# A change to a kernel

A Trainium2 kernel in Tile. Each change is traced through the code before it is run; then its result is given, and at the end why.

## The inputs

From the reference program:

~~~python
D_MODEL = 2048
BATCH = 1
SEQ = 512
DEPTH = 2
EPS = 1e-6
GLA_HEADS = 4
GLA_DK = D_MODEL // 16
GLA_DV = D_MODEL // 8
GLA_LOWRANK = 16
GLA_TAU = 16.0
GLA_CHUNK = 64
FOX_HEADS = 8
FOX_DH = D_MODEL // 16
FOX_W = FOX_HEADS * FOX_DH
FOX_BLOCK = 128
S5_WIDTH = D_MODEL
S5_GROUP_CH = 16
S5_GROUPS = S5_WIDTH // S5_GROUP_CH
S5_STATE = 64
N_EVEN = (DEPTH + 1) // 2
N_ODD = DEPTH // 2
AB_SIZES = (GLA_HEADS * GLA_DK, GLA_HEADS * GLA_DK, GLA_HEADS * GLA_DV, GLA_LOWRANK, GLA_HEADS * GLA_DV,
            FOX_W, FOX_W, FOX_W, FOX_HEADS, FOX_W)
AB_IN = sum(AB_SIZES)
MIX_W = GLA_HEADS * GLA_DV + FOX_W
D_MIX = D_MODEL
SSD_WIDTH = D_MIX // 2
SSD_HEAD_DIM = 64
SSD_HEADS = SSD_WIDTH // SSD_HEAD_DIM
SSD_GROUPS = 2
SSD_STATE = 128
SSD_CONV = 4
SSD_CHUNK = 128
SSD_CONV_DIM = SSD_WIDTH + 2 * SSD_GROUPS * SSD_STATE
CFM_WIDTH = D_MIX // 4
CFM_KERNEL = 31
ATT_WIDTH = D_MIX // 4
ATT_HEAD_DIM = 64
ATT_V_DIM = 2 * ATT_HEAD_DIM
ATT_HEADS = ATT_WIDTH // ATT_V_DIM
def setup_inputs(seed=0):
    out = dict(first_inputs(seed))
    for name, value in second_inputs(seed + 1).items():
        if name != "x":
            out[name + "_2"] = value
    return out
def setup_inputs(seed=0):
    import zlib
    import numpy as np
    out = dict(_drawn_inputs(seed))
    spreads = {}
    factors = {'ab_norm_g': 5.294,
     'gla_alpha_b': 8.0,
     'gla_head_g': 8.0,
     'fox_f_b': 4.839,
     'c_norm_g': 8.0,
     's5_lambda_re': 8.0,
     's5_lambda_im': 4.259,
     's5_log_step': 4.439,
     's5_b_re': 5.997,
     's5_b_im': 6.022,
     's5_c_re': 6.051,
     's5_c_im': 6.004,
     'glu_b': 8.0,
     'final_norm_g': 4.75,
     'norm_w_2': 3.55,
     'ssd_conv_b_2': 4.32,
     'ssd_norm_w_2': 6.207,
     'cfm_conv_b_2': 8.0,
     'cfm_ln_w_2': 8.0,
     'cfm_ln_b_2': 8.0,
     'att_q_norm_w_2': 8.0,
     'att_k_norm_w_2': 8.0,
     'att_lambda_q1_2': 8.0,
     'att_lambda_k1_2': 8.0,
     'att_lambda_q2_2': 4.272,
     'att_lambda_k2_2': 3.241,
     'att_subln_w_2': 8.0}
    for name, (base, spread) in spreads.items():
        noise = np.random.default_rng([zlib.crc32(name.encode()), seed]).standard_normal(out[name].shape)
        drawn = base * np.exp(spread * noise) if base else spread * noise
        out[name] = __import__('jax').numpy.asarray(drawn.astype(out[name].dtype))
    for name, factor in factors.items():
        out[name] = (out[name] * factor).astype(out[name].dtype)
    return out
~~~

## The kernel

This version passes the check below. Parts that the changes do not touch are left out, as marked.

~~~python
import math
from contextlib import ExitStack
import numpy as np
import concourse.bass as bass
import concourse.tile as tile
from concourse import mybir
F32 = mybir.dt.float32
F32R = mybir.dt.float32r
BF16 = mybir.dt.bfloat16
I32 = mybir.dt.int32
U8 = mybir.dt.uint8
AF = mybir.ActivationFunctionType
ALU = mybir.AluOpType
AX = mybir.AxisListType
D = 2048
S = 512
KT = 16
NC4 = 4
EPS = 1e-6
KQ = 4
RATES = {"prep": 1.15, "gla": 2.0, "fox": 2.0, "s5": 4.0, "norm": 1.687, "ssd": 1.479,
# ... lines 22 to 28 stand in the diff
LOG1P = [1.0, -0.49999997, 0.33333162, -0.24996647, 0.19965568, -0.16454108,
         0.13430125, -0.10131047, 0.06408779, -0.03023201, 0.00910598, -0.00128514]
def host_constants():
    out = {}
    out["c_ident"] = np.eye(128, dtype=np.float32)
    i = np.arange(128)
    levels = []
    for s in (1, 2, 4, 8, 16, 32, 64):
        same = (i[:, None] // (2 * s)) == (i[None, :] // (2 * s))
        even = (i[:, None] // s) % 2 == 0
        odd = (i[None, :] // s) % 2 == 1
        levels.append(same & even & odd)
# ... lines 41 to 55 left out
class Kern:
    def __init__(self, ctx, tc, I, O):
        self.ctx, self.tc, self.nc = ctx, tc, tc.nc
        self.I, self.O = I, O
# ... lines 60 to 63 left out
        self.xo_p = P("xo", 19)
        self.mx_p = P("mx", 4)
        self.hl_p = P("hl", 17)
        self.ev_p = P("ev", 4)
        self.wraw_p = P("wraw", 4)
        self.whl_p = P("whl", 3)
        self.tmp_p = P("tmp", 8)
        self.sm_p = P("sm", 4)
        self.pp = P("pp", 4, space=bass.MemoryType.PSUM)
# ... lines 73 to 77 left out
        self.unit_i = 0
# ... lines 79 to 89 left out
        nc, I = self.nc, self.I
# ... lines 91 to 96 left out
    def nm(self, s):
        self.n += 1
        return f"{s}{self.n}"
    def ev(self, shape=(128, 512), dt=F32):
        return self.ev_p.tile(list(shape), dt, tag="ev", name=self.nm("ev"))
    def tmp(self, shape=(128, 512), dt=F32, tag="t"):
        return self.tmp_p.tile(list(shape), dt, tag=tag, name=self.nm(tag))
    def small(self, shape, dt=F32, tag=None, bufs=None):
        tag = tag or f"s{shape[-1]}"
        return self.sm_p.tile(list(shape), dt, tag=tag, name=self.nm(tag),
                              bufs=bufs or (2 if tag in ("gst", "al4", "rm16", "rs16", "rt16", "selr") else 4))
    def xo(self, shape=(128, 512), dt=F32):
        return self.xo_p.tile(list(shape), dt, tag="xo", name=self.nm("xo"))
    def mx(self, shape=(128, 512), dt=F32):
        return self.mx_p.tile(list(shape), dt, tag="mx", name=self.nm("mx"))
    def axp(self, shape=(128, 512)):
        return self.ax.tile(list(shape), F32, tag="ax", name=self.nm("ax"))
    def ones_col(self, v):
        if v not in self.onesn:
            t = self.const.tile([128, 1], F32, name=self.nm("oc"))
# ... lines 117 to 119 left out
    def columns(self, items):
        nc = self.nc
        raw = self.tmp([128, 128])
        views, n = [], 0
        for src, scale in items:
            m = src.shape[0] // 128
            nc.sync.dma_start(out=raw[n:n + m, :], in_=src.rearrange("(k p) -> k p", p=128))
            views.append((n, m, scale))
            n += m
        ps = self.axp((128, 128))
        nc.tensor.transpose(ps[:, 0:n], raw[0:n, :], self.ident[0:n, 0:n])
        t = self.par.tile([128, n], F32, name=self.nm("col"))
        nc.vector.tensor_copy(out=t, in_=ps[:, 0:n])
        for n0, m, scale in views:
# ... lines 134 to 136 left out
        return [t[:, n0:n0 + m] for n0, m, _ in views]
    def newton_rsqrt(self, m, shape):
        nc = self.nc
        y = self.small(shape, tag=f"rs{shape[-1]}")
# ... lines 141 to 145 left out
        for _ in range(3):
# ... lines 147 to 150 left out
    def chunk_sums(self, out, x):
        for c in range(NC4):
            cs = slice(c * 128, (c + 1) * 128)
            self.nc.vector.tensor_tensor_scan(out=out[:, cs], data0=self.ones128[0:x.shape[0], :], data1=x[:, cs],
                                              initial=0.0, op0=ALU.mult, op1=ALU.add)
    def rs_columns(self, acc, n, eps=EPS):
        nc = self.nc
        ps = self.axp((128, 4))
        for c in range(NC4):
            nc.tensor.matmul(ps[:, c:c + 1], acc[:, c * 128:(c + 1) * 128], self.ones_col(1.0), start=True, stop=True)
# ... lines 161 to 163 left out
    def bcast_rows(self, col):
        nc = self.nc
        ps = self.axp()
# ... lines 167 to 169 left out
        nc.vector.tensor_tensor(out=lo, in0=col, in1=hi.bitcast(F32), op=ALU.subtract)
        for i, part in enumerate((hi.bitcast(F32), lo)):
# ... lines 172 to 176 left out
    def unit(self, W, k0, c0, n=UC):
        if (k0, c0) in self.ahead:
            return self.ahead.pop((k0, c0))
        with self.tc.high_priority():
            return self.unit_(W, k0, c0, n)
    def unit_(self, W, k0, c0, n):
        nc = self.nc
        raw = self.wraw_p.tile([128, KQ, UC], F32, tag="raw", name=self.nm("raw"))
        nc.sync.dma_start(out=raw[:, :, :n],
                          in_=W[k0 * 128:(k0 + KQ) * 128, c0:c0 + n].rearrange("(k p) c -> p k c", p=128))
        hl = self.whl_p.tile([128, 2, KQ, UC], F32R, tag="whl", name=self.nm("whl"))
        nc.scalar.copy(out=hl[:, 0, :, :n], in_=raw[:, :, :n])
        eng = nc.gpsimd if self.unit_i % 4 == 3 else nc.vector
        self.unit_i += 1
        eng.tensor_tensor(out=hl[:, 1, :, :n], in0=raw[:, :, :n],
                          in1=hl[:, 0, :, :n].bitcast(F32), op=ALU.subtract)
        return hl
    def job_fm(self, W, c0, X, evac, order=(0, 1, 2, 3)):
        nc = self.nc
        ps = [self.pp.tile([128, 512], F32, tag="pp", name=self.nm("pp")) for _ in range(2)]
        for qi, kq in enumerate(order):
            hl = self.unit(W, kq * KQ, c0)
            for j in range(KQ):
                k = kq * KQ + j
                first, last = qi + j == 0, qi == len(order) - 1 and j == KQ - 1
                x = X(k)
                for m in range(2):
                    wh = hl[:, 0, j, m * 128:(m + 1) * 128]
                    wl = hl[:, 1, j, m * 128:(m + 1) * 128]
                    nc.tensor.matmul(ps[m], wh, x[:, 0, :], start=first, stop=False)
                    nc.tensor.matmul(ps[m], wh, x[:, 1, :], start=False, stop=False)
                    nc.tensor.matmul(ps[m], wl, x[:, 0, :], start=False, stop=last)
            self.mix()
# ... lines 210 to 236 stand in the diff
        if scale is None:
            nc.scalar.copy(out=hl[:, 0, :], in_=t)
            nc.vector.tensor_tensor(out=hl[:, 1, :], in0=t, in1=hl[:, 0, :].bitcast(F32), op=ALU.subtract)
        else:
            nc.scalar.activation(out=hl[:, 0, :], in_=t, func=AF.Copy, scale=scale)
            nc.vector.scalar_tensor_tensor(out=hl[:, 1, :], in0=t, scalar=scale, in1=hl[:, 0, :].bitcast(F32),
                                           op0=ALU.mult, op1=ALU.subtract)
        return hl
    def splitter(self, tiles, scale=None):
        made = {}
        def X(k):
# ... lines 248 to 251 left out
        return X
    def add_mixer(self, gen, rate, lane=0):
        self.lanes[lane].append([gen, rate, 0.0])
    def mix(self):
        for lane in self.lanes:
            if lane:
                m = lane[0]
                m[2] += m[1]
                while m[2] >= 1:
                    m[2] -= 1
                    try:
                        next(m[0])
                    except StopIteration:
                        lane.pop(0)
                        break
# ... lines 267 to 277 left out
    def square_acc(self, k, t, scale=None, name="acc"):
# ... lines 279 to 289 left out
    def load_x(self, resid, W):
# ... lines 291 to 293 left out
        raw = []
        for c in range(8):
            if c < 4 and c % 2 == 0:
                pair = self.whl_p.tile([128, 2, KQ, UC], F32, tag="whl", name=self.nm("xr"))
            t = pair[:, c % 2] if c < 4 else self.wraw_p.tile([128, KQ, UC], F32, tag="raw", name=self.nm("xr"))
            nc.sync.dma_start(out=t, in_=self.I["x"][0, :, c * 256:(c + 1) * 256].rearrange("(t p) c -> p t c", p=128))
            raw.append(t)
            if c == 0:
                g_col, = self.columns([(self.I["ab_norm_g"][0], None)])
            if c in AHEAD:
                k0 = AHEAD[c]
                self.ahead[k0, 0] = self.unit(W, k0, 0)
        for k in range(KT):
            ps = self.axp()
            for t in range(NC4):
                nc.tensor.transpose(ps[:, t * 128:(t + 1) * 128], raw[k // 2][:, t, k % 2 * 128:(k % 2 + 1) * 128],
                                    self.ident)
            self.XH[k] = self.split(ps, g_col[:, k:k + 1])
            xt = self.xo()
            nc.vector.tensor_copy(out=xt, in_=ps)
            self.XT.append(xt)
            self.out_tile(k, xt)
        I = self.I
        n = ("head", "alpha", "c", "glu", "final", ("d", 0), ("d", 1))
        self.cols = dict(zip(n, self.columns([
            (I["gla_head_g"][0], 0.5), (I["gla_alpha_b"][0], None), (I["c_norm_g"][0], None), (I["glu_b"][0], 0.5),
            (I["final_norm_g"], None), (I["norm_w_2"][0], None), (I["norm_w_2"][1], None)])))
    def rs_pair(self):
        col = self.rs_columns(self.acc, D)
        rc = self.par.tile([128, 4], F32, tag="rscol", name=self.nm("rscol"))
        self.nc.vector.tensor_copy(out=rc, in_=col)
        ps = self.bcast_rows(col)
        row = self.par.tile([128, 512], F32, tag="rsrow", name=self.nm("rsrow"))
        self.nc.scalar.copy(out=row, in_=ps)
        return rc, row
# ... lines 329 to 343 stand in the diff
        self.next_resid = next_resid
        new = []
        for c in range(0, KT, 2):
            rt = [self.ev() for _ in range(2)]
            for m in range(2):
                nc.sync.dma_start(out=rt[m], in_=resid_dram[c + m])
            def evac(m, ps, c=c, rt=rt):
                k = c + m
                r = rt[m]
                xt = self.xo()
                if order == "same":
                    nc.vector.tensor_tensor(out=xt, in0=ps, in1=r, op=ALU.add)
                elif order == "to_uj":
                    v = lambda t: t.rearrange("p (j u) -> p u j", u=4)
                    nc.vector.tensor_tensor(out=xt.rearrange("p (u j) -> p u j", u=4), in0=v(ps), in1=v(r),
                                            op=ALU.add)
                else:
                    v = lambda t: t.rearrange("p (u j) -> p u j", u=4)
                    nc.vector.tensor_tensor(out=xt.rearrange("p (j u) -> p u j", u=4), in0=v(ps), in1=v(r),
                                            op=ALU.add)
                new.append(xt)
                self.out_tile(k, xt)
            self.job_fm(W, c * 128, X, evac, k_order)
        self.XT = new
    def out_tile(self, k, xt):
# ... lines 369 to 375 left out
        elif kind == "tm":
            ps = self.axp()
            for t in range(NC4):
                nc.tensor.transpose(ps[:, t * 128:(t + 1) * 128], xt[:, t * 128:(t + 1) * 128], self.ident)
            r = self.ev([128, 4, 128])
            nc.scalar.copy(out=r.rearrange("p t c -> p (t c)"), in_=ps)
# ... lines 382 to 386 left out
    def gate_mul(self, ps, o, rsrow):
        nc = self.nc
        g = self.ev()
        nc.vector.tensor_tensor(out=g, in0=ps, in1=rsrow, op=ALU.mult)
        th = self.ev()
        nc.scalar.activation(out=th, in_=g, func=AF.Tanh, scale=0.5)
        s = self.ev()
# ... lines 394 to 406 left out
    def layer_ab(self, resid, next_resid, order="to_uj", back=None):
        nc, I = self.nc, self.I
        W = I["ab_w_in"][0]
        OQ, OK, OV, OLR, OG, FQ, FK, FV, FF, FG = 0, 512, 1024, 2048, 2064, 3088, 4112, 5136, 6160, 6168
        hg, ab_b = self.cols["head"], self.cols["alpha"]
        a_up = self.xo([16, 512])
# ... lines 413 to 421 left out
        rscol, rsrow = self.rs_pair()
        X = lambda k: self.XH[k]
        O = [None] * 16
        qk = {}
        vt = {}
        dk_scale = 128 ** -0.5
        def ev_qk(which, tag, h0, scale):
            def evac(m, ps):
                t = self.xo()
                if scale is None:
                    nc.vector.tensor_tensor(out=t, in0=ps, in1=rsrow, op=ALU.mult)
                else:
                    nc.vector.scalar_tensor_tensor(out=t, in0=ps, scalar=scale, in1=rsrow,
                                                   op0=ALU.mult, op1=ALU.mult)
                qk[which, h0 + m] = t
# ... lines 437 to 443 stand in the diff
        def small_cols():
            raw = self.tmp([128, KT, 24], tag="t")
            nc.sync.dma_start(out=raw[:, :, 0:16], in_=W[:, OLR:OLR + 16].rearrange("(k p) c -> p k c", p=128))
            nc.sync.dma_start(out=raw[:, :, 16:24], in_=W[:, FF:FF + 8].rearrange("(k p) c -> p k c", p=128))
            st = self.whl_p.tile([128, KT, 104], F32R, tag="whl", name=self.nm("smst"))
            nc.vector.memset(st.rearrange("p k c -> p (k c)").bitcast(F32), 0.0)
            for s0, n, d0 in ((0, 16, 0), (16, 8, 32)):
                nc.scalar.copy(out=st[:, :, d0:d0 + n], in_=raw[:, :, s0:s0 + n])
                nc.vector.tensor_tensor(out=st[:, :, 64 + d0:64 + d0 + n], in0=raw[:, :, s0:s0 + n],
                                        in1=st[:, :, d0:d0 + n].bitcast(F32), op=ALU.subtract)
            ps = self.axp()
            for k in range(KT):
                x = X(k)
                for i in range(2):
                    nc.tensor.matmul(ps[0:104, :], st[:, k, :], x[:, i, :], start=(k == 0 and i == 0),
                                     stop=(k == KT - 1 and i == 1))
            lo = self.tmp([40, 512], tag="t")
            nc.scalar.copy(out=lo, in_=ps[64:104, :])
            sm = self.tmp([40, 512], tag="t")
            nc.vector.tensor_tensor(out=sm, in0=ps[0:40, :], in1=lo, op=ALU.add)
            sc = self.xo([40, 512])
            nc.vector.tensor_tensor(out=sc, in0=sm, in1=rsrow[0:40, :], op=ALU.mult)
            return sc
        def log_sig(z, out):
            l1 = self.log1p_exp_neg_abs(z)
            nc.vector.scalar_tensor_tensor(out=out, in0=z, scalar=0.0, in1=l1, op0=ALU.min, op1=ALU.subtract)
        def fox_c(sc):
# ... lines 471 to 483 left out
            nc.vector.scalar_tensor_tensor(out=lf, in0=zz, scalar=0.0, in1=a, op0=ALU.min, op1=ALU.subtract)
# ... lines 485 to 487 left out
            nc.vector.tensor_tensor_scan(out=c, data0=ones, data1=lf, initial=0.0, op0=ALU.mult,
                                         op1=ALU.subtract)
            hl = self.xo([40, 512], F32R)
            nc.vector.memset(hl.bitcast(F32), 0.0)
            nc.vector.tensor_copy(out=hl[32:40, :], in_=c)
            lo = self.tmp([40, 512], tag="t")
            nc.vector.tensor_tensor(out=lo[32:40, :], in0=c, in1=hl[32:40, :].bitcast(F32), op=ALU.subtract)
            nc.scalar.copy(out=hl[0:8, :], in_=lo[32:40, :])
            return hl
# ... lines 497 to 507 left out
        def gla_head(sc, h):
            q, k, v = qk["gq", h], qk["gk", h], vt["g", h]
# ... lines 510 to 518 left out
            for c in range(NC4):
                cs = slice(c * 128, (c + 1) * 128)
                nc.tensor.matmul(ps[:, cs], k[:, cs], q[:, cs], start=True, stop=True)
# ... lines 522 to 525 left out
            for li, s in enumerate((1, 2, 4, 8, 16, 32, 64)):
# ... lines 527 to 530 left out
                nc.vector.tensor_tensor(out=v3(e)[:, :, 0:s], in0=r, in1=v3(b)[:, :, 0:s], op=ALU.subtract)
                nc.vector.tensor_tensor(out=v3(e)[:, :, s:], in0=v3(b)[:, :, s:], in1=r, op=ALU.subtract)
# ... lines 533 to 540 left out
                for c in range(NC4):
                    cs = slice(c * 128, (c + 1) * 128)
                    nc.tensor.matmul(ps[:, c * 64:(c + 1) * 64], G[:, cs], odd(G[:, cs]), start=True, stop=True)
# ... lines 544 to 552 left out
            nc.vector.tensor_tensor(out=c3(ke), in0=c3(b)[:, :, 127:128].to_broadcast([128, 4, 128]),
                                    in1=c3(b), op=ALU.subtract)
# ... lines 555 to 560 left out
            for c in range(3):
                cs = slice(c * 128, (c + 1) * 128)
                nc.tensor.transpose(ps[:, cs], ke[:, cs], self.ident)
            kt = self.tmp(tag="t")
            nc.scalar.copy(out=kt[:, 0:384], in_=ps[:, 0:384])
            yield
            po = [self.axp(), self.axp()]
            st = None
            for c in range(NC4):
                cs = slice(c * 128, (c + 1) * 128)
                for half in range(2):
                    nc.tensor.matmul(po[half][:, cs], v[c][:, half * 128:(half + 1) * 128], at[:, cs],
                                     start=True, stop=(c == 0))
                    if c > 0:
                        nc.tensor.matmul(po[half][:, cs], st[:, half * 128:(half + 1) * 128], qe[:, cs],
                                         start=False, stop=True)
                if c < 3:
                    pS = self.axp()
                    nc.tensor.matmul(pS[:, 0:256], kt[:, cs], v[c], start=True, stop=True)
                    ns = self.small([128, 256], tag="gst")
                    if c == 0:
                        nc.scalar.copy(out=ns, in_=pS[:, 0:256])
                    else:
                        nc.vector.scalar_tensor_tensor(out=ns, in0=st, scalar=el[:, c:c + 1], in1=pS[:, 0:256],
                                                       op0=ALU.mult, op1=ALU.add)
                    st = ns
                yield
            sq = [self.tmp(tag="t") for _ in range(2)]
            for half in range(2):
                nc.scalar.activation(out=sq[half], in_=po[half], func=AF.Square)
                o = (q, k)[half]
                nc.scalar.activation(out=o, in_=po[half], func=AF.Copy,
# ... lines 593 to 601 left out
        def fox_head(h, lfhl):
            q, k, v = qk["fq", h], qk["fk", h], vt["f", h]
            po = None
            for qb in range(NC4):
                n = (qb + 1) * 128
                ps = self.axp()
                qs = slice(qb * 128, n)
# ... lines 609 to 619 left out
            nc.scalar.copy(out=q, in_=po)
# ... lines 621 to 628 left out
        with ExitStack() as st:
            sc = lfhl = None
            for job in AB_ORDER.split():
                kind, p = job[0], int(job[1:])
                if kind == "G":
                    self.job_fm(W, OQ + p * 256, X, ev_qk("gq", "q", 2 * p, dk_scale))
                    self.job_fm(W, OK + p * 256, X, ev_qk("gk", "k", 2 * p, None))
                    if sc is None:
                        levr = self.wraw_p.tile([128, 7, 128], F32, tag="raw", name=self.nm("levr"))
                        nc.sync.dma_start(out=levr, in_=I["c_levels"])
# ... lines 639 to 656 stand in the diff
                    base = OG + i * 128 if i < 8 else FG + (i - 8) * 128
                    def evac(m, ps, i=i):
                        while O[i + m] is None:
                            self.pump()
                        self.gate_mul(ps, O[i + m], rsrow)
                    self.job_fm(W, base, X, evac)
                else:
                    self.add_mixer(back, RATES["prep"], 1)
            while self.lanes[0]:
                self.pump()
            self.out_proj(I["ab_w_out"][0], O, resid[1], next_resid, order=order)
            self.flush()
    def softmax_rows(self, ps, n, scale, post):
        nc = self.nc
        mx = self.small([128, 1], tag="mx")
        nc.vector.tensor_reduce(out=mx, in_=ps[:, 0:n], op=ALU.max, axis=AX.X)
        nm = self.small([128, 1], tag="nmx")
        nc.vector.tensor_scalar(out=nm, in0=mx, scalar1=-scale, scalar2=None, op0=ALU.mult)
        p = self.tmp(tag="t")
        sm = self.small([128, 1], tag="sum")
        nc.scalar.activation(out=p[:, 0:n], in_=ps[:, 0:n], func=AF.Exp, scale=scale, bias=nm, accum_out=sm)
# ... lines 678 to 684 left out
    def transpose_p(self, p, qb):
        nc = self.nc
        n = (qb + 1) * 128
        ps = self.axp()
# ... lines 689 to 691 left out
        nc.scalar.copy(out=pt[:, 0:qb + 1, :].rearrange("p s q -> p (s q)"), in_=ps[:, 0:n])
        return pt
    def exp_exact(self, x, shape, alloc=None):
# ... lines 695 to 704 left out
        nc.vector.tensor_scalar(out=n, in0=t, scalar1=magic, scalar2=None, op0=ALU.subtract)
# ... lines 706 to 717 left out
    def sincos_exact(self, x, f):
# ... lines 719 to 724 left out
        TS(out=k, in0=t, scalar1=magic, scalar2=None, op0=ALU.subtract)
# ... lines 726 to 735 left out
        STT(out=cq, in0=m, scalar=0.0, in1=a, op0=ALU.is_equal, op1=ALU.subtract)
        TS(out=a, in0=m, scalar1=3.0, scalar2=None, op0=ALU.is_equal)
        STT(out=sq, in0=m, scalar=1.0, in1=a, op0=ALU.is_equal, op1=ALU.subtract)
# ... lines 739 to 753 left out
        TT(out=co, in0=co, in1=a, op=ALU.subtract)
# ... lines 755 to 758 left out
    def cmul(self, eng, out_r, out_i, ar, ai, br, bi, t1, t2, conj_b=False):
        eng.tensor_tensor(out=t1, in0=ai, in1=bi, op=ALU.mult)
        eng.tensor_tensor(out=t2, in0=ar, in1=bi, op=ALU.mult)
        eng.tensor_tensor(out=out_r, in0=ar, in1=br, op=ALU.mult)
        eng.tensor_tensor(out=out_i, in0=ai, in1=br, op=ALU.mult)
        eng.tensor_tensor(out=out_r, in0=out_r, in1=t1, op=ALU.add if conj_b else ALU.subtract)
        eng.tensor_tensor(out=out_i, in0=out_i, in1=t2, op=ALU.subtract if conj_b else ALU.add)
    def slice64(self):
        if not self.slices:
            t = self.prep_p.tile([128, 8, 64], F32, tag="pr", name=self.nm("pr"))
            self.slices = [t[:, i, :] for i in range(8)]
        return self.slices.pop()
    def s5_params(self, keep):
        nc, I = self.nc, self.I
# ... lines 773 to 776 left out
        cols = {n: keep.tile(sh, F32, name="s5" + n) for n in ("lbr", "lbi", "cfr", "cfi")}
# ... lines 778 to 801 left out
        c2, s2, a = f(), f(), f()
# ... lines 803 to 833 left out
        dst = [cols["lbr"], cols["lbi"], cols["cfr"], cols["cfi"], cols["rho"], pw[:, 0, 0, :], pw[:, 0, 1, :]]
        ps = self.axp()
# ... lines 836 to 854 left out
        ps = self.axp((32, 64))
# ... lines 856 to 866 left out
    def s5_blocks(self):
        nc, I = self.nc, self.I
        cols, pw, dcol, id16, own = self.s5c
        pr = lambda shape: self.prep_p.tile(shape, F32, tag="pr", name=self.nm("pr"))
        for blk in range(16):
            ns = slice(blk * 4, blk * 4 + 4)
            bc = lambda t, w: t[:, ns].unsqueeze(2).to_broadcast([128, 4, w])
            eng = nc.vector if blk % 3 else nc.gpsimd
# ... lines 875 to 935 left out
            for i in range(2):
# ... lines 937 to 940 left out
                vt = self.tmp([128, 4, 128])
# ... lines 942 to 964 left out
    def layer_c(self, resid, next_resid, order="from_uj"):
        nc, I = self.nc, self.I
        W = I["c_w_in"][0]
# ... lines 968 to 970 left out
        rscol, rsrow = self.rs_pair()
        X = self.splitter(xt, scale=g_col)
# ... lines 973 to 981 left out
        def block(b):
            ut = us.pop(b)
            psY = self.ax.tile([128, 4, 128], F32, tag="ax", name=self.nm("psY"))
            for h in range(2):
# ... lines 986 to 993 left out
                cs = wm(5).unsqueeze(2).to_broadcast([128, 2, 2, 128])
# ... lines 995 to 1022 left out
            sq, xh = self.tmp([128, 4, 128]), self.tmp([128, 4, 128])
# ... lines 1024 to 1034 left out
        with ExitStack() as st:
# ... lines 1036 to 1048 left out
            for c in range(8):
                def evac(m, ps, c=c):
                    g = self.ev()
                    nc.vector.scalar_tensor_tensor(out=g, in0=ps, scalar=0.25, in1=rsrow, op0=ALU.mult,
                                                   op1=ALU.mult)
                    th = self.ev()
                    nc.scalar.activation(out=th, in_=g, func=AF.Tanh, scale=2.0)
                    nc.vector.scalar_tensor_tensor(out=g, in0=th, scalar=1.0, in1=g, op0=ALU.add, op1=ALU.mult)
                    nc.sync.dma_start(out=gates[2 * c + m], in_=g)
# ... lines 1058 to 1060 left out
            for c in range(8):
# ... lines 1062 to 1064 left out
                def evac(m, ps, c=c, gs=gs):
                    k = 2 * c + m
                    th = self.ev()
                    nc.scalar.activation(out=th, in_=ps, func=AF.Tanh, scale=0.5, bias=hb[:, k:k + 1])
                    g = gs[m]
                    nc.vector.scalar_tensor_tensor(out=th, in0=th, scalar=1.0, in1=Z[k], op0=ALU.add, op1=ALU.mult)
                    nc.gpsimd.tensor_tensor(out=Z[k], in0=th, in1=g, op=ALU.mult)
                self.job_fm(I["glu_w"][0], c * 256, ZX, evac)
            self.out_proj(I["c_w_out"][0], Z, resid[1], next_resid, order=order)
    def layer_d(self, l, resid, next_resid=None, final_norm=False, last=False):
        nc, I = self.nc, self.I
        TT, TS, STT = nc.vector.tensor_tensor, nc.vector.tensor_scalar, nc.vector.scalar_tensor_tensor
        W = I["w_in_2"][l]
        OZ, OX, ODT, OA, OGT, OCZ, OQ, OK, OV, OAZ = 0, 1024, 2560, 2576, 3088, 3600, 4112, 4624, 5136, 5648
        lam_init = 0.8 - 0.6 * math.exp(-0.3 * l)
        c3 = lambda t: t.rearrange("p (c i) -> p c i", c=4)
        st = ExitStack()
        dp = st.enter_context(self.tc.tile_pool(name=f"d{l}", bufs=1))
        dx = lambda shape=(128, 512): dp.tile(list(shape), F32, tag="dx", bufs=4, name=self.nm("dx"))
        def cols(src, n, parts=128, scale=None, name="dc"):
# ... lines 1085 to 1089 left out
        def rows(src, n, parts=128, name="dr"):
# ... lines 1091 to 1095 left out
        if not final_norm:
            rscol, rsrow = self.rs_pair()
            scale = g_col
        else:
# ... lines 1100 to 1115 left out
            rscol = self.par.tile([128, 4], F32, tag="rscol", name=self.nm("rscol"))
# ... lines 1117 to 1130 left out
        X = self.splitter(xt, scale=scale)
        O = [None] * KT
        def dt_stage():
            raw = self.tmp([128, KT, 16])
            nc.sync.dma_start(out=raw, in_=W[:, ODT:ODT + 16].rearrange("(k p) c -> p k c", p=128))
            sw = self.whl_p.tile([128, KT, 48], F32R, tag="whl", name=self.nm("smst"))
# ... lines 1137 to 1159 left out
            cs = self.tmp([16, 512])
# ... lines 1161 to 1181 left out
        def att_setup():
            rope = self.tmp([128, 4, 2, 64])
            nc.sync.dma_start(out=rope, in_=I["c_rope"])
            tabs = {}
# ... lines 1186 to 1197 left out
            nlam = dp.tile([128, 1], F32, name="nlam")
# ... lines 1199 to 1201 left out
        def att_rope(src, tab):
# ... lines 1203 to 1213 left out
            rs = self.newton_rsqrt(ss, [128, 16])
# ... lines 1215 to 1233 left out
        def att_pair(hp, qs_, ks_, vs, tabs, nlam, sub):
# ... lines 1235 to 1238 left out
            for hh in range(2):
# ... lines 1240 to 1282 left out
                rs = self.newton_rsqrt(ss, [128, 4])
# ... lines 1284 to 1301 left out
        def ssd(XB, adram, dac, el, ds, dsk, g):
# ... lines 1303 to 1305 left out
            for c in range(NC4):
                cs = slice(c * 128, (c + 1) * 128)
# ... lines 1308 to 1312 left out
            for c in range(3):
                cs = slice(c * 128, (c + 1) * 128)
# ... lines 1315 to 1319 left out
            for i in range(4 * g, 4 * g + 4):
# ... lines 1321 to 1329 left out
                for c in range(NC4):
                    cs = slice(c * 128, (c + 1) * 128)
                    nc.tensor.transpose(ps[:, cs], x[:, cs], self.ident)
# ... lines 1333 to 1338 left out
                for hh in range(2):
                    h = 2 * i + hh
                    for c in range(NC4):
                        cs = slice(c * 128, (c + 1) * 128)
                        TS(out=rb[hh][:, cs], in0=rb[hh][:, cs], scalar1=dac[:, c, 32 + h:33 + h], scalar2=0.0,
                           op0=ALU.subtract, op1=ALU.min)
                    nc.scalar.activation(out=rb[hh], in_=rb[hh], func=AF.Exp)
                    TT(out=rb[hh], in0=rb[hh], in1=cbm[g], op=ALU.mult)
                    for c in range(NC4):
                        cs = slice(c * 128, (c + 1) * 128)
                        nc.tensor.matmul(psD[hh * 64:(hh + 1) * 64, cs],
                                         xd[:, c * 128 + hh * 64:c * 128 + (hh + 1) * 64], rb[hh][:, cs],
# ... lines 1351 to 1357 left out
                for c in range(3):
                    cs = slice(c * 128, (c + 1) * 128)
                    nc.tensor.matmul(psS[:, cs], btok[g][:, c, :], xs[:, cs], start=True, stop=True)
                S = self.tmp()
                h2 = lambda ap: ap.rearrange("p (h d) -> p h d", h=2)
                nc.scalar.copy(out=S[:, 0:128], in_=psS[:, 0:128])
                for c in (1, 2):
                    cs, pv = slice(c * 128, (c + 1) * 128), slice((c - 1) * 128, c * 128)
                    TT(out=h2(S[:, cs]), in0=h2(S[:, pv]),
                       in1=el[:, c, 2 * i:2 * i + 2].unsqueeze(2).to_broadcast([128, 2, 64]), op=ALU.mult)
                    TT(out=S[:, cs], in0=S[:, cs], in1=psS[:, cs], op=ALU.add)
                yield
                psO = self.axp((128, 384))
                for c in range(3):
                    cs = slice(c * 128, (c + 1) * 128)
                    nc.tensor.matmul(psO[:, cs], S[:, cs], C[:, (c + 1) * 128:(c + 2) * 128], start=True,
# ... lines 1374 to 1380 left out
        def cfm(U, w, b, lw, lb):
            Y = [None] * 4
            def tap(i, d):
# ... lines 1384 to 1392 left out
                else:
                    p = self.tmp()
                    nc.scalar.activation(out=p[:, d:], in_=u, func=AF.Copy, scale=k)
# ... lines 1396 to 1403 left out
            sm = [self.tmp() for _ in range(2)]
# ... lines 1405 to 1423 left out
                TT(out=Y[i], in0=Y[i], in1=ps, op=ALU.mult)
            yield
            for i in range(4):
                TS(out=Y[i], in0=Y[i], scalar1=lw[:, i:i + 1], scalar2=lb[:, i:i + 1], op0=ALU.mult, op1=ALU.add)
                th = self.tmp()
                nc.scalar.activation(out=th, in_=Y[i], func=AF.Tanh, scale=2.0)
                STT(out=Y[i], in0=th, scalar=1.0, in1=Y[i], op0=ALU.add, op1=ALU.mult)
                O[8 + i] = Y[i]
# ... lines 1432 to 1441 stand in the diff
        cw4, cb4, cb31, lw, lb, nw, sub = self.columns([
            (flat(I["ssd_conv_w_2"][l]), 0.5), (I["ssd_conv_b_2"][l], 0.5), (I["cfm_conv_b_2"][l], None),
            (I["cfm_ln_w_2"][l], 0.25), (I["cfm_ln_b_2"][l], 0.25), (I["ssd_norm_w_2"][l], 0.5),
            (I["att_subln_w_2"][l], 0.5 * (1.0 - lam_init))])
        cw31, = self.columns([(flat(I["cfm_conv_w_2"][l]), 0.5)])
        cw4, cw31 = by_tile(cw4, 12), by_tile(cw31, 4)
        dsk = dp.tile([128, 8], F32, name="dsk")
        dall = rows(I["ssd_d_2"][l], 16)
        for hh in range(2):
            nc.vector.tensor_copy(out=dsk[hh * 64:(hh + 1) * 64, :],
# ... lines 1452 to 1465 stand in the diff
                    i = 2 * j + m
                    x = self.ev()
                    TT(out=x, in0=ps, in1=rsrow, op=ALU.mult)
                    y = self.xo()
                    conv_silu(x, cw4, cb4, i, y)
                    XB[i] = y
                self.job_fm(W, OX + j * 256, X, evac)
            self.add_mixer(ssd(XB, *dt[0], dsk, g), RATES["ssd"])
        def cfm_jobs(_):
            for j in range(2):
                def evac_a(m, ps, j=j):
                    t = self.xo()
                    TT(out=t, in0=ps, in1=rsrow, op=ALU.mult)
                    U[2 * j + m] = t
                self.job_fm(W, OA + j * 256, X, evac_a)
                def evac_g(m, ps, j=j):
                    g = self.ev()
# ... lines 1483 to 1486 left out
                self.job_fm(W, OGT + j * 256, X, evac_g)
            self.add_mixer(cfm(U, cw31, cb31, lw, lb), RATES["cfm"], 1)
        def gate_job(base, o0, j, after=None):
            def evac(m, ps):
                i = o0 + 2 * j + m
                while O[i] is None:
                    self.pump()
                self.gate_mul(ps, O[i], rsrow)
                if after is not None:
                    after(i)
            self.job_fm(W, base + j * 256, X, evac)
        def ssd_sq(i):
            sq = self.tmp()
            nc.scalar.activation(out=sq, in_=O[i], func=AF.Square, scale=0.5)
            if not acc:
                acc.append(sq)
            else:
                nc.gpsimd.tensor_tensor(out=acc[0], in0=acc[0], in1=sq, op=ALU.add)
        def ssd_norm(_):
            ps = self.bcast_rows(self.rs_columns(acc[0], 1024))
            for i in range(8):
                STT(out=O[i], in0=O[i], scalar=nw[:, i:i + 1], in1=ps, op0=ALU.mult, op1=ALU.mult)
        do = {"T": lambda _: dt.append(dt_stage()), "A": att_jobs, "S": ssd_jobs, "C": cfm_jobs, "N": ssd_norm,
              "a": lambda j: gate_job(OAZ, 12, j), "s": lambda j: gate_job(OZ, 0, j, ssd_sq),
              "c": lambda j: gate_job(OCZ, 8, j)}
        for job in D_ORDER.split():
            do[job[0]](int(job[1:]))
        self.flush()
        if last:
            self.out_proj_tm(I["w_out_2"][l], O, resid[1], self.O["y"], (3, 0, 1, 2))
        else:
            self.out_proj(I["w_out_2"][l], O, resid[1], next_resid, k_order=(3, 0, 1, 2))
        st.close()
# ... lines 1520 to 1525 left out
def emit(tc, I, O):
    with ExitStack() as ctx:
# ... lines 1528 to 1532 left out
        with tc.tile_pool(name="s5keep", bufs=1) as keep, tc.tile_pool(name="prep", bufs=6) as k.prep_p:
            k.layer_ab(r_ab, r_c, order="to_uj", back=k.s5_prep(keep))
        k.acc2_col = k.cols["final"]
        k.layer_c(r_c, (None, None), order="from_uj")
        k.layer_d(0, r_d0, r_d1, final_norm=True)
        k.layer_d(1, r_d1, last=True)
def kernel(**inputs):
# ... lines 1540 to 1544 left out
    I = {n: nc.dram_tensor(n, a.shape, mybir.dt.from_np(a.dtype), kind="ExternalInput").ap()
# ... lines 1546 to 1551 left out
~~~

## The check

Each version is built for the chip and then run in the instruction-level simulator with its race detector on. The run must end, and the outputs must be finite and agree with the reference within bounds. A version can fail by a data race, a semaphore race, a deadlock, NaN or inf, wrong values, a read of memory that it has not written, or a refusal by the build. The simulator fills memory that was never written with NaN and refuses most reads of bytes that still belong to an earlier tile. Tile gives a tile its slot at its first write; tiles of one tag take their slots in the order in which the code first writes them, while other ready work may be reordered; a deadlock over slots is found when the kernel is built. The race detector takes semaphore waits and drains, with what follows from them, as order. Queue order serves between TensorE's matmuls and transposes, except in the row-tile case below; on another engine it does not order a compute instruction's write after an earlier compute instruction's read, whatever the distance. It also counts as data races, when nothing orders them, two engines on one PSUM bank and 32-partition quadrant, reads included; two matmuls from different row tiles of one tiling mode into one bank and quadrant; and two Pool instructions in which different Q7 cores both read or both write the same 16 partitions, the cores being counted from each operand's start partition. A wait on an engine's compute instruction covers its earlier compute instructions. Most reads of SBUF or PSUM bytes last written under another tensor's name are refused, padding included.

## Change 1, to the kernel above

~~~diff
--- before.py
+++ after.py
@@ -22,7 +22,7 @@
          "att": 1.626, "cfm": 0.827}
 AHEAD = {1: 0, 5: 4}
 CFM_POOL = 1
-D_ORDER = "A0 T0 A1 S0 S1 a0 C0 a1 s0 s1 s2 s3 N0 c0 c1"
+D_ORDER = "A0 A1 T0 S0 S1 a0 C0 a1 s0 s1 s2 s3 N0 c0 c1"
 AB_ORDER = "G0 F0 b0 G1 F1 g0 F2 g1 F3 g2 g3 g4 g5 g6 g7"
 TCARGS = {"schedule_with_timeline_sim": True}
 UC = 256
@@ -210,27 +210,47 @@
         with self.tc.high_priority(offset=2000):
             for m in range(2):
                 evac(m, ps[m])
-    def job_tm(self, W, c0, X, evac, order=(0, 1, 2, 3)):
-        nc = self.nc
-        ps = [self.pp.tile([128, 2, 256], F32, tag="pp", name=self.nm("pp")) for _ in range(2)]
-        for qi, kq in enumerate(order):
-            hl = self.unit(W, kq * KQ, c0)
-            for j in range(KQ):
-                k = kq * KQ + j
-                first, last = qi + j == 0, qi == len(order) - 1 and j == KQ - 1
+    def unit_w(self, W, k0, cols):
+        nc = self.nc
+        with self.tc.high_priority():
+            raw = self.wraw_p.tile([128, 2, 512], F32, tag="raw", name=self.nm("raw"))
+            r = lambda c0, n: W[k0 * 128:(k0 + 2) * 128, c0:c0 + n].rearrange("(k p) c -> p k c", p=128)
+            if cols[1] == cols[0] + 256:
+                nc.sync.dma_start(out=raw, in_=r(cols[0], 512))
+            else:
+                for i in range(2):
+                    nc.sync.dma_start(out=raw[:, :, i * 256:(i + 1) * 256], in_=r(cols[i], 256))
+            hl = self.whl_p.tile([128, 2, 2, 512], F32R, tag="whl", name=self.nm("whl"))
+            nc.scalar.copy(out=hl[:, 0], in_=raw)
+            eng = nc.gpsimd if self.unit_i % 4 == 3 else nc.vector
+            self.unit_i += 1
+            eng.tensor_tensor(out=hl[:, 1], in0=raw, in1=hl[:, 0].bitcast(F32), op=ALU.subtract)
+        return hl
+    def job_tw(self, W, cols, X, evac, order=(0, 1, 2, 3)):
+        nc = self.nc
+        ps = [self.pp.tile([128, 512], F32, tag="pp", name=self.nm("pp")) for _ in range(NC4)]
+        k0s = [kq * KQ + j for kq in order for j in (0, 2)]
+        def token_tile(t, parts, first, last):
+            ts = slice(t * 128, (t + 1) * 128)
+            n = len(parts)
+            for i, (hl, j, k) in enumerate(parts):
                 x = X(k)
-                for t in range(NC4):
-                    o = ps[t // 2][:, t % 2, :]
-                    xh = x[:, 0, t * 128:(t + 1) * 128]
-                    xl = x[:, 1, t * 128:(t + 1) * 128]
-                    st = first and t % 2 == 0
-                    nc.tensor.matmul(o, xh, hl[:, 0, j, :], start=st, stop=False, skip_group_check=True)
-                    nc.tensor.matmul(o, xh, hl[:, 1, j, :], start=False, stop=False, skip_group_check=True)
-                    nc.tensor.matmul(o, xl, hl[:, 0, j, :], start=False, stop=last, skip_group_check=True)
+                nc.tensor.matmul(ps[t], x[:, 0, ts], hl[:, 0, j, :], start=first and i == 0, stop=False)
+                nc.tensor.matmul(ps[t], x[:, 0, ts], hl[:, 1, j, :], start=False, stop=False)
+                nc.tensor.matmul(ps[t], x[:, 1, ts], hl[:, 0, j, :], start=False, stop=last and i == n - 1)
+        parts = lambda k0: [(hl, j, k0 + j) for hl in (self.unit_w(W, k0, cols),) for j in range(2)]
+        for qi, k0 in enumerate(k0s[:-2]):
+            p = parts(k0)
+            for t in range(NC4):
+                token_tile(t, p, qi == 0, False)
             self.mix()
-        with self.tc.high_priority(offset=2000):
-            for t in range(NC4):
-                evac(t, ps[t // 2][:, t % 2, :])
+        p = parts(k0s[-2]) + parts(k0s[-1])
+        for t in range(NC4):
+            token_tile(t, p, False, True)
+            with self.tc.high_priority(offset=2000):
+                evac(t, ps[t])
+            if t % 2:
+                self.mix()
     def split(self, t, scale=None):
         nc = self.nc
         hl = self.hl_p.tile([128, 2, 512], F32R, tag="hl", name=self.nm("hl"))
@@ -329,15 +349,15 @@
     def out_proj_tm(self, W, tiles, resid_tok, y, k_order=(0, 1, 2, 3)):
         nc = self.nc
         X = self.splitter(tiles)
-        for c in range(8):
-            rs = [self.ev([128, 2, 256]) for _ in range(2)]
+        for c in range(4):
+            rs = [self.ev() for _ in range(NC4)]
+            cs = slice(c * 512, (c + 1) * 512)
             for t in range(NC4):
-                nc.sync.dma_start(out=rs[t // 2][:, t % 2, :], in_=resid_tok[t, :, c * 256:(c + 1) * 256])
-            def evac(t, ps, c=c, rs=rs):
-                r = rs[t // 2][:, t % 2, :]
-                nc.vector.tensor_tensor(out=r, in0=ps, in1=r, op=ALU.add)
-                nc.sync.dma_start(out=y[0, t * 128:(t + 1) * 128, c * 256:(c + 1) * 256], in_=r)
-            self.job_tm(W, c * 256, X, evac, k_order)
+                nc.sync.dma_start(out=rs[t], in_=resid_tok[t, :, cs])
+            def evac(t, ps, cs=cs, rs=rs):
+                nc.vector.tensor_tensor(out=rs[t], in0=ps, in1=rs[t], op=ALU.add)
+                nc.sync.dma_start(out=y[0, t * 128:(t + 1) * 128, cs], in_=rs[t])
+            self.job_tw(W, (c * 512, c * 512 + 256), X, evac, k_order)
     def out_proj(self, W, tiles, resid_dram, next_resid, order="same", k_order=(0, 1, 2, 3)):
         nc = self.nc
         X = self.splitter(tiles)
@@ -437,7 +457,7 @@
             return evac
         def ev_v(dst):
             def evac(t, ps):
-                nc.scalar.activation(out=dst[t // 2][:, t % 2, :], in_=ps, func=AF.Copy, scale=rscol[:, t:t + 1])
+                nc.scalar.activation(out=dst[t], in_=ps, func=AF.Copy, scale=rscol[:, t:t + 1])
             return evac
         lf_hl = {}
         la = {}
@@ -639,18 +659,19 @@
                         nc.vector.tensor_copy(out=lev, in_=levr)
                         sc = small_cols()
                         lfhl = fox_c(sc)
-                    for h in (2 * p, 2 * p + 1):
-                        t = [self.xo([128, 2, 256]) for _ in range(2)]
-                        vt["g", h] = [t[c // 2][:, c % 2, :] for c in range(4)]
-                        self.job_tm(W, OV + h * 256, X, ev_v(t))
+                    t = [self.xo() for _ in range(NC4)]
+                    for i in range(2):
+                        vt["g", 2 * p + i] = [t[c][:, i * 256:(i + 1) * 256] for c in range(4)]
+                    self.job_tw(W, (OV + p * 512, OV + p * 512 + 256), X, ev_v(t))
                     self.add_mixer(gla_pair(sc, p), RATES["gla"])
                 elif kind == "F":
                     self.job_fm(W, FQ + p * 256, X, ev_qk("fq", "q", 2 * p, dk_scale))
                     self.job_fm(W, FK + p * 256, X, ev_qk("fk", "k", 2 * p, None))
-                    t = [self.xo([128, 2, 256]) for _ in range(2)]
-                    self.job_tm(W, FV + p * 256, X, ev_v(t))
-                    vt["f", 2 * p] = [t[c // 2][:, c % 2, 0:128] for c in range(4)]
-                    vt["f", 2 * p + 1] = [t[c // 2][:, c % 2, 128:256] for c in range(4)]
+                    if p % 2 == 0:
+                        t = [self.xo() for _ in range(NC4)]
+                        self.job_tw(W, (FV + p * 256, FV + p * 256 + 256), X, ev_v(t))
+                        for i in range(4):
+                            vt["f", 2 * p + i] = [t[c][:, i * 128:(i + 1) * 128] for c in range(4)]
                     self.add_mixer(fox_pair(p, lfhl), RATES["fox"])
                 elif kind == "g":
                     i = 2 * p
@@ -1432,10 +1453,11 @@
                 yield
         tabs, nlam = att_setup()
         dt = []
-        def ev_tok(dst):
+        def ev_tok(*dst):
             def evac(t, ps):
-                nc.scalar.activation(out=dst[t // 2][:, t % 2, :], in_=ps, func=AF.Copy,
-                                     scale=rscol[:, t:t + 1])
+                for i in range(2):
+                    nc.scalar.activation(out=dst[i][t // 2][:, t % 2, :], in_=ps[:, i * 256:(i + 1) * 256],
+                                         func=AF.Copy, scale=rscol[:, t:t + 1])
             return evac
         flat = lambda t: t.rearrange("t c -> (t c)")
         by_tile = lambda t, n: t.rearrange("p (t k) -> p k t", k=n)
@@ -1452,14 +1474,15 @@
                                   in_=dall[hh * 64:(hh + 1) * 64, :].rearrange("p (i h) -> p h i", h=2)[:, hh, :])
         XB = [None] * 12
         U = [None] * 4
-        acc = []
+        acc, vs = [], []
         def att_jobs(hp):
-            qkv = []
-            for base in (OQ, OK, OV):
-                t = [self.xo([128, 2, 256]) for _ in range(2)]
-                self.job_tm(W, base + hp * 256, X, ev_tok(t))
-                qkv.append(t)
-            self.add_mixer(att_pair(hp, *qkv, tabs, nlam, sub), RATES["att"])
+            pair = lambda: [self.xo([128, 2, 256]) for _ in range(2)]
+            q, k = pair(), pair()
+            self.job_tw(W, (OQ + hp * 256, OK + hp * 256), X, ev_tok(q, k))
+            if hp == 0:
+                vs.extend((pair(), pair()))
+                self.job_tw(W, (OV, OV + 256), X, ev_tok(*vs))
+            self.add_mixer(att_pair(hp, q, k, vs[hp], tabs, nlam, sub), RATES["att"])
         def ssd_jobs(g):
             for j in ((4, 5, 0, 1), (2, 3))[g]:
                 def evac(m, ps, j=j):
~~~

### Trace

1. The diff, hunk by hunk.
 - `D_ORDER`: `T0` moves behind `A1`.
 - `job_tm` goes; `unit_w` comes (tags raw, whl), as does `job_tw` (four `pp` banks at once).
 - `out_proj_tm`: 4 column blocks of 512, four `ev` tiles each.
 - `ev_v`: writes `dst[t]`, 512 wide.
 - G jobs: one `job_tw` for two heads, four `xo` tiles. F jobs: V for four heads at even `p`, four `xo` tiles; none at odd `p`.
 - `ev_tok`: two destinations, two activations per token tile.
 - `att_jobs`: Q and K in one job, both V pairs at `hp == 0`, held in `vs`.

2. Shapes of `unit_w`. `raw` is [128,2,512] F32, 4096 bytes a partition, the same as [128,4,256]. `hl` is [128,2,2,512], 8192 bytes, as before. Both halves of `hl` are written whole (scalar copy into plane 0, subtract into plane 1) before any matmul. Both branches of the DMA fill all 512 columns of `raw`. GpSimd touches only SBUF. This closes.

3. Does `job_tw` cover K and accumulate rightly? `k0s` for order (0,1,2,3) is 0,2,4,...,14. Trips 0 to 5 do k = 0..11, with `start` only at qi 0, i 0, first matmul. The tail takes k0 = 12 and 14, four parts, with `stop` at i = 3. For (3,0,1,2), k0s is 12,14,0,...,10, tail 8 and 10. Each `ps[t]` is a full 2 KiB bank of its own, so one `first_mm` per bank. The Trainium skill's PSUM page says such a matmul clears the bits of the whole bank in its quadrants, and no second group shares it. An output of 512 fp32 columns is just one bank. Correct.

4. Is a PSUM bank evacuated while PE writes it? Evacuation of `ps[t]` follows its last matmul; the next write goes to bank t+1. No conflict. The next job's `pp` tiles wait for the evacuations. The tail holds two `whl` tiles at once out of three, and no unit comes between, so that tag advances.

5. `ahead`: `load_x` makes keys (0,0) and (4,0), popped by `job_fm` on `OQ` at G0, c0 = 0. `job_tw` never looks them up. Fine.

6. Indexing of V. GLA: `t[c][:, i*256:...]`, head 2p+i, columns OV+p*512+i*256: right. Fox: columns FV+p*256 .. +512 hold heads 2p..2p+3, 128 each: right. Attention: `dst[0]` gets columns 0-255 (Q), `dst[1]` 256-511 (K); for V the two head pairs. `out_proj_tm`: residual and output use one `cs`. Values agree.

7. `out_proj_tm` uses four `ev` tiles, with four slots. The next block's DMAs wait for the store of the earlier ones, which depends only on earlier work. It closes.

8. Now `xo`, 19 slots. Which tiles live how long in `layer_ab`? `a_up`, `sc` and the `hl` from `fox_c` are `xo`. Each GLA head writes its output into `o = (q, k)[half]`, so both tiles stay as O until `out_proj`. Fox copies `po` into `q`, so q stays while k and V can go. `gate_mul` returns nothing and works on O[i].

9. First trips in the new code: `a_up` 1, G0 q,k 5, `sc` 6, `lfhl` 7, V 11; F0 q,k 15, V 19. Full, with nothing yet to be freed.

10. G1 asks for 8 more. GLA pair 0 frees 4 V tiles; fox pair 0 frees 2 k tiles. F0's V stays: `vt["f", 2]` and `vt["f", 3]` are read by fox pair 1, whose q and k come from F1, behind G1. So 13 remain (3 long-lived, 4 O from GLA, 2 fox q, 4 fox V). q and k of G1 make 17, V makes 21. Two too many, unless `sc` and `a_up` are let go before GLA pair 1 has V. Their readers are in omitted lines, so this point alone is not certain. Before the change F0's V (2 tiles) died with fox pair 0 and the count here was 17.

11. F2 and F3 do not depend on `sc` or `a_up`. After GLA is done: `lfhl` 1, GLA O 8, fox q 4 = 13. F2 adds q,k 4 and V 4: 21. Slots may come early: g0 has finished O[0], and its split may take the one `hl` slot not held by the 16 XH tiles, giving 20; a k may die once its scores are done.

12. At F3: `lfhl` 1, GLA O 8, fox q of heads 0-5 6, V of F2 4 = 19; less O[0] if split early, 18. F3 then asks for q6, q7, k6, k7 in code order. At most q6 gets a slot. What frees another? V waits on fox heads 6 and 7, which need q and k of F3. `lfhl` also waits on those heads. The O tiles wait for splits whose `hl` slots wait for XH, read by all later gate jobs; those jobs need `pp` banks behind F3's evacuation into q7. The ring closes.

13. Does the count contradict the passing code? The old F3 had nominally 1+8+6 = 15, then q,k 19, V 21, also above 19. With O[0] split it is 20, and there q and k of F3 all fit, so heads can begin and a k can die before the second V tile is written. So that version can move, with V requested last. In the new one V is held already, and q and k cannot all fit: 22 against 19. The difference is real, though omitted lines in `gate_mul` and fox could shorten a lifetime.

14. Layer D: A0 takes q 2, k 2, V 4; A1 takes 4: 12, the same total as before, and pair 1's V is held earlier. `T0` behind `A1` still precedes `S0`, which reads `dt[0]`. No fault seen.

15. Weighing. Arithmetic, banks, and indices hold. The fault is the longer life of fox V across G1 and F3, in a tag of 19 slots with in-order first writes: the next q or k waits for a slot whose release needs that q or k. The builder would meet this as a slot cycle before any run. The forecast is a deadlock; the doubt left is in omitted lifetimes.

Verdict before the run: it deadlocks (chance of passing: 22 in 100).

### Result

The version deadlocked.

~~~text
DeadlockException: Deadlock detected!
Tile hl1196_8114 (needed by I-8115, InstTensorCopy from kernel.py::258) is waiting for a slot of tag 'hl' of pool 'hl' (bufs=17); all of that tag's slots are held by hl1195_8105, hl15_140, hl19_153, hl23_167, hl27_181, hl31_195, hl35_209, hl39_223, hl43_237, hl47_251, hl51_265, hl55_279, hl59_293, hl63_307, hl67_321, hl71_335, hl75_349.
Tile xo915_6067 (needed by I-6068, InstTensorScalarPtr from kernel.py::454) is waiting for a slot of tag 'xo' of pool 'xo' (bufs=19); all of that tag's slots are held by xo103_540, xo114_660, xo115_662, xo130_740, xo188_1227, xo189_1229, xo325_2143, xo326_2145, xo380_2521, xo381_2523, xo498_3398, xo499_3400, xo640_4430, xo641_4432, xo697_4763, xo698_4764, xo699_4765, xo700_4766, xo914_6065.
Tile pp943_6331 (needed by I-6340, InstMatmult from kernel.py::206) is waiting for a slot of tag 'pp' of pool 'pp' (bufs=4); all of that tag's slots are held by pp863_5786, pp916_6069, pp917_6070, pp942_6330.
Tile whl989_6609 (needed by I-6610, InstTensorCopy from kernel.py::188) is waiting for a slot of tag 'whl' of pool 'whl' (bufs=3); all of that tag's slots are held by whl945_6334, whl962_6423, whl975_6518.
Tile raw1049_6948 (needed by I-6949, InstDMACopy from kernel.py::185) is waiting for a slot of tag 'raw' of pool 'wraw' (bufs=4); all of that tag's slots are held by raw1008_6687, raw1019_6764, raw1036_6853, raw988_6607.
Tile pr973_6473 (needed by I-6479, InstTensorTensor from kernel.py::782) is waiting for a slot of tag 'pr' of pool 'prep' (bufs=6); all of that tag's slots are held by pr928_6193, pr929_6194, pr938_6318, pr939_6322, pr971_6471, pr972_6472.
If the tiles on a line above must be live at the same time, raise bufs= for their tag or give some of them another tag.
  line 1571, in kernel: with tile.TileContext(nc, **TCARGS) as tc:
~~~

## Trying a fix

Step 12 found this. Of the 19 `xo` slots, xo697 to xo700 are F2's V and xo914 is q6; xo915 is q7, refused. Pair 3's half of V must leave `xo`; a `raw` slot holds exactly [128, 4, 256] F32, and F0's V had the same slip.

~~~diff
--- before.py
+++ after.py
@@ -669,8 +669,15 @@
                     self.job_fm(W, FK + p * 256, X, ev_qk("fk", "k", 2 * p, None))
                     if p % 2 == 0:
-                        t = [self.xo() for _ in range(NC4)]
-                        self.job_tw(W, (FV + p * 256, FV + p * 256 + 256), X, ev_v(t))
+                        v0 = [self.xo([128, 2, 256]) for _ in range(2)]
+                        v1 = self.wraw_p.tile([128, NC4, 256], F32, tag="raw", name=self.nm("fv"))
+                        dst = [(v0[c // 2][:, c % 2, :], v1[:, c, :]) for c in range(NC4)]
+                        def ev_fv(t, ps, dst=dst):
+                            for i in range(2):
+                                nc.scalar.activation(out=dst[t][i], in_=ps[:, i * 256:(i + 1) * 256],
+                                                     func=AF.Copy, scale=rscol[:, t:t + 1])
+                        self.job_tw(W, (FV + p * 256, FV + p * 256 + 256), X, ev_fv)
                         for i in range(4):
-                            vt["f", 2 * p + i] = [t[c][:, i * 128:(i + 1) * 128] for c in range(4)]
+                            vt["f", 2 * p + i] = [dst[c][i // 2][:, i % 2 * 128:(i % 2 + 1) * 128]
+                                                  for c in range(NC4)]
                     self.add_mixer(fox_pair(p, lfhl), RATES["fox"])
                 elif kind == "g":
~~~

Pair 2's two V tiles die with its heads. At F3 `xo` then holds `lfhl`, 7 GLA outputs and 6 fox q, which is 14; q and k of F3 make 18 of 19. G1 returns to 17. The new load is on `raw`: at most two of four slots hold V at once, so weight units keep two and can advance. The tile sizes do not grow. A hidden fault in layers C or D, which the build had not reached, is the main risk. Chance of passing: 77 in 100.

The patched version passed the check.

The run confirms that the patched version passes the check; it was not run on a chip. The patch cures the fault and keeps every wide V job. It gives up up to two `raw` slots of lookahead and one wide activation per token tile. "must leave `xo`" is too strong: packing by head pair inside `xo` gives 14 + 2, and q6, q7, k6 make 19, though k6 must then go before k7. That packing is given here only as a count: `fox_pair`, which decides whether k6 can go in time, is left out.

## Why change 1 failed

Tile's rule decides the case: tiles of one tag are first written in code order, and a slot comes free only after its tile's last reader. Before the change each fox V tile served one head pair and was requested after that pair's q and k, so its release never depended on the next pair's q or k. With the change F2's four V tiles also serve heads 6 and 7, so they stay in `xo` until q and k of F3 have been written and read, while q7 waits for one of the 19 slots. The patch lowers the number of tiles that `xo` has to hold and leaves `bufs` unchanged.

On a chip. The build stops while the instructions are being ordered, so no program exists and nothing reaches a chip.

The trace in hindsight. Steps 12 and 13 decide the case and hold. The closing words of step 9, "with nothing yet to be freed", are not supported: `add_mixer(gla_pair(sc, p), RATES["gla"])` comes before F0, and `mix()` advances that generator during F0's jobs, so tiles of G0 may already be free when F0's V is written. The verdict does not rest on them.

The result settles step 10's open doubt: F0's V living across G1, nominally 21 tiles, did not stop the build, which went on to F3. What freed those slots is in left-out lines. Step 11's hope of one early split is borne out, likely by hl1195.

Steps 8 and 12 rested partly on the left-out ends of `gate_mul` and `fox_head`. Step 14 saw no fault in the reordering of `T0`; the failing build did not test it, but the patched version keeps that order and passes.

To carry over. When a change widens a load so that one tile serves several later consumers, recount each slot's last reader at every later job of that tag. Where the bytes are placed, and with which consumer they are packed, can decide whether the in-order first writes advance.
